# A change to a kernel

A Trainium2 kernel in raw Bass. Each change is traced through the code before it is run; then its result is given, and at the end why.

## The inputs

From the reference program:

~~~python
D_MODEL = 1024
BATCH = 1
SEQ = 512
DEPTH = 2
HEAD_DIM = 64
N_HEADS = D_MODEL // HEAD_DIM
A_KV_HEADS = 4
CMP_BLOCK = 32
CMP_STRIDE = 16
CMP_HIDDEN = 256
SEL_BLOCK = 64
N_SELECT = 16
WINDOW_A = 512
QUERY_BLOCK = 128
B_KV_HEADS = 2
WINDOW_B = 128
N_A_LAYERS = max(1, DEPTH // 2)
D_FF = 2816
CONV_WIDTH = 3
ROPE_THETA = 10000.0
EPS = 1e-6
NEG = -1e30
FORCE = 1e6
A_SPLIT = [N_HEADS * HEAD_DIM] + [A_KV_HEADS * HEAD_DIM] * 6 + [3 * N_HEADS]
A_IN_COLS = sum(A_SPLIT)
N_EVEN = (DEPTH + 1) // 2
N_ODD = DEPTH // 2
BLOCK = 128
A_HEADS = 8
A_KV_HEADS_2 = 2
A_GROUP = A_HEADS // A_KV_HEADS_2
A_HEAD_DIM = D_MODEL // 16
A_WINDOW = 128
A_WIDTH = A_HEADS * A_HEAD_DIM
A_KV_WIDTH = A_KV_HEADS_2 * A_HEAD_DIM
B_WIDTH = D_MODEL // 2
POOL_WINDOWS = (2, 4, 8, 16)
B_GROUPS = len(POOL_WINDOWS)
B_GROUP_DIM = B_WIDTH // B_GROUPS
EVEN_IN = A_WIDTH + 2 * A_KV_WIDTH + B_WIDTH
C_HEADS = 8
C_NOPE = 64
C_ROPE = 32
C_VDIM = 64
C_Q_RANK = D_MODEL // 4
D_BLOCKS = 8
def setup_inputs(seed=0):
    out = dict(first_inputs(seed))
    for name, value in second_inputs(seed + 1).items():
        if name != "x":
            out[name + "_2"] = value
    return out
def setup_inputs(seed=0):
    import zlib
    import numpy as np
    out = dict(_drawn_inputs(seed))
    spreads = {}
    factors = {'norm_attn': 5.98,
     'kv_norm': 8.0,
     'b_sinks': 13.401,
     'e_norm_mix_2': 4.47,
     'e_sink_2': 8.0,
     'e_pool_scale_2': 4.854,
     'o_norm_mix_2': 10.96,
     'o_g_cq_2': 42.315,
     'o_g_ckv_2': 47.186,
     'o_conv_b_2': 23.68,
     'o_lru_ba_2': 200.0,
     'o_lru_bx_2': 64.0,
     'final_norm_2': 23.195,
     'norm_mlp_2': 7.159}
    for name, (base, spread) in spreads.items():
        noise = np.random.default_rng([zlib.crc32(name.encode()), seed]).standard_normal(out[name].shape)
        drawn = base * np.exp(spread * noise) if base else spread * noise
        out[name] = jnp.asarray(drawn.astype(out[name].dtype))
    for name, factor in factors.items():
        out[name] = (out[name] * factor).astype(out[name].dtype)
    return out
~~~

## The kernel

This version passes the check below. Parts that the changes do not touch are left out, as marked.

~~~python
from contextlib import ExitStack
import numpy as np
import concourse.bass as bass
from concourse import mybir
F32 = mybir.dt.float32
F32R = mybir.dt.float32r
BF16 = mybir.dt.bfloat16
ALU = mybir.AluOpType
ACT = mybir.ActivationFunctionType
AX_X = mybir.AxisListType.X
P = 128
SEQ = 512
# ... lines 13 to 19 left out
THETA = 10000.0
# ... lines 21 to 23 left out
NSA_HEADS, NSA_GROUPS = 16, 4
CMP_STRIDE, CMP_BLOCK, CMP_HIDDEN = 16, 32, 256
CMP_N = SEQ // CMP_STRIDE
HALF_TOK = SEQ // 2
CMP_WIN = CMP_N - 1
# ... lines 29 to 34 left out
POOL_WINDOWS = (2, 4, 8, 16)
POOL_PAD = 8
POOL_LEN = SEQ + 2 * POOL_PAD
CHUNK = 8
LAYERS = ("nsa", "ffn", "swa", "ffn", "even", "mlp", "odd", "mlp")
PHASES = {
    "nsa": (("cmp_in", 2), ("k", 2), ("cmp_w1", 4), ("q", 3), ("gate", 1), ("q_last", 1), ("v", 2), ("out", 4)),
    "swa": (("q", 3), ("kv", 1), ("q_last", 1), ("out", 4)),
    "even": (("u", 2), ("kv", 1), ("q", 1), ("pool", 1), ("q_last", 1), ("out", 4)),
    "odd": (("xr", 2), ("cq", 1), ("gates0", 1), ("ckv", 1), ("xg0", 1), ("gates1", 1), ("xg1", 1), ("uq", 1),
            ("ukv", 1), ("out", 4)),
    "ffn": (("in0", 16), ("out0", 4), ("in2", 6), ("out1", 4), ("out2", 4)),
    "mlp": (("in0", 8), ("out0", 4), ("in2", 4), ("out1", 4), ("in3", 4), ("out2", 4), ("out3", 4)),
}
OUTER = {
    "ffn": {"out0": (8, 0, 8), "out1": (8, CHUNK, 16), "out2": (6, 0, 22)},
    "mlp": {"out0": (8, 0, 4), "out1": (8, CHUNK, 8), "out2": (8, 0, 12), "out3": (8, CHUNK, 16)},
}
INNER = {
    "ffn": {"in0": (0, 0), "in2": (0, 16)},
    "mlp": {"in0": (0, 0), "in2": (0, 8), "in3": (CHUNK, 12)},
}
LAST_PHASE = {"nsa": "out", "swa": "out", "even": "out", "odd": "out", "ffn": "out2", "mlp": "out3"}
HIGH_STEP, LOW_STEP = 6, 11
# ... lines 59 to 65 stand in the diff
    out, n = [], 0
    for kind in layers:
        out.append(n)
        n += amount.get(kind, 0)
    return out + [n]
def unit_plan(layers):
    first, n = [], 0
    for kind in layers:
        at = {}
        for name, count in PHASES[kind]:
            at[name] = n
            n += count
        first.append(at)
    return first, n
def vector_columns():
    at, n = {}, 0
    for name, cols in (
        ("norm_attn0", 8), ("norm_attn1", 8), ("norm_ffn0", 8), ("norm_ffn1", 8), ("kv_norm", 8),
        ("e_norm", 8), ("o_norm", 8), ("norm_mlp0", 8), ("norm_mlp1", 8), ("final1", 8), ("final", 8),
        ("pool_scale", 4), ("g_cq", 2), ("g_ckv", 1), ("conv_w", 16), ("conv_b", 4),
        ("lru_ba", 8), ("lru_bx", 8), ("lru_lam", 8),
        ("ffn_w0", 132), ("ffn_b0", 44), ("ffn_w1", 132), ("ffn_b1", 44), ("cmp_pos", 32), ("eps", 1), ("eps2", 1), ("fold", 8),
    ):
        at[name] = n
# ... lines 90 to 104 left out
        self.n = n + times * per
def rows_of(head):
    return slice(HD * (head % 2), HD * (head % 2) + HD)
def span(t, n=1):
    return slice(t * P, (t + n) * P)
def build_program(nc, d, layers=LAYERS):
    first, n_units = unit_plan(layers)
    L_END = len(layers)
    with ExitStack() as ctx:
        def sb(name, shape, dt=F32):
            return ctx.enter_context(nc.sbuf_tensor(name, shape, dt))
        def overlay(*groups, size, before=0):
            out = {}
            for group in groups:
                with ExitStack() as part:
                    if before:
                        part.enter_context(nc.sbuf_tensor(f"before_{group[0][0]}", [P, before // 4], F32))
                    for name, shape, dt in group:
                        out[name] = part.enter_context(nc.sbuf_tensor(name, shape, dt))
            if size:
                ctx.enter_context(nc.sbuf_tensor(f"region_{groups[0][0][0]}", [P, size // 4], F32))
            return out
        h = sb("h", [P, KD, SEQ])
        normal = overlay(
# ... lines 129 to 140 stand in the diff
        half_mid = CHUNK * 2 * SEQ * 4
        second = overlay(
            [("kdup", [P, NSA_GROUPS, 2, SEQ], F32), ("vall", [P, QT, 2, NSA_GROUPS, HD], F32),
             ("c_prob_t", [P, NSA_GROUPS, SEQ], F32)],
            [("kdup_", [P, NSA_GROUPS, 2, SEQ], F32), ("vall_", [P, QT, 2, NSA_GROUPS, HD], F32),
             ("kz", [P, 2, 2, SEQ], F32)],
            [("kd2", [P, 2, SEQ], F32), ("va2", [P, QT, 2, HD], F32), ("pool_s", [P, 2, POOL_LEN], F32),
             ("pool_u", [P, 2, POOL_LEN], F32), ("inv_cnt", [P, 4, SEQ], F32), ("kz2", [P, SEQ], F32),
             ("vz2", [P, SEQ], F32)],
            [("lru_x", [P, LRU_TILES, SEQ], F32), ("lru_g", [P, LRU_TILES, SEQ], F32),
             ("lru_ri", [P, 4, 2, SEQ], F32)],
            size=0, before=half_mid,
        )
        mids = overlay(
            [("mid", [P, 2 * CHUNK, 2, SEQ], F32R)],
            [("cmp_x", [P, 2, 2, 8, P], F32R), ("q_all", [P, 8, SEQ], F32)],
            [("below", [P, 4, SEQ], F32), ("q_even", [P, 4, SEQ], F32)],
            [("under_sq", [P, 6, SEQ], F32), ("lru_sq", [P, 2, SEQ], F32), ("lru_late", [P, 4, SEQ], F32)],
            size=2 * half_mid,
        )
        mid, cmp_x = mids["mid"], mids["cmp_x"]
        kdup, vall, kz, c_prob_t = (second[x] for x in ("kdup", "vall", "kz", "c_prob_t"))
        kd2, va2, pool_s, pool_u, inv_cnt, kz2, vz2 = (
            second[x] for x in ("kd2", "va2", "pool_s", "pool_u", "inv_cnt", "kz2", "vz2"))
        QUERY = {"nsa": mids["q_all"], "swa": mids["q_all"], "even": mids["q_even"]}
        lru_x, lru_g, lru_ri = (second[x] for x in ("lru_x", "lru_g", "lru_ri"))
        lru_sq = mids["lru_sq"]
        temps = overlay(
            [("prob", [P, 2, 2, SEQ], F32), ("prob_t", [P, 2, 2, SEQ], F32),
# ... lines 170 to 178 left out
            [("lru_early", [P, 4, SEQ], F32), ("xr_in", [P, 2, LEAD + SEQ + LEAD], F32), ("lat", [P, 3, SEQ], F32),
             ("lat_sq", [P, 3, SEQ], F32)],
            [("sq_all", [P, KD, SEQ], F32)],
            [("under_kr", [P, 4, SEQ], F32), ("kr_z", [P, SEQ], F32), ("kr_t", [P, SEQ], F32),
             ("mla_t", [P, 2, SEQ], F32)],
            [("p_", [P, 2, 2, SEQ], F32), ("pt_", [P, 2, 2, SEQ], F32), ("mla_v", [P, QT, MLA_HEADS, HD], F32)],
            size=24 * 1024 + 256,
        )
        prob, prob_t, rope_t, zq = (temps[x] for x in ("prob", "prob_t", "rope_t", "zq"))
        conv_in, conv_out, silu_a, ffn_y = (temps[x] for x in ("conv_in", "conv_out", "silu_a", "ffn_y"))
        relu_z, mlp_u = temps["relu_z"], temps["mlp_u"]
        cmp_f, kt, hid, cmp_a, kcz, kct = (temps[x] for x in ("cmp_f", "kt", "hid", "cmp_a", "kcz", "kct"))
        gate_z, pos_a, c_shift, c_prob = (temps[x] for x in ("gate_z", "pos_a", "c_shift", "c_prob"))
        sq_all = temps["sq_all"]
        xr_in, lat, lat_sq, mla_v = (temps[x] for x in ("xr_in", "lat", "lat_sq", "mla_v"))
        kr_z, kr_t, mla_t = (temps[x] for x in ("kr_z", "kr_t", "mla_t"))
        def decay(n):
            return (mids["lru_late"] if n >= 4 else temps["lru_early"])[:, n % 4, :]
        vec = sb("vec", [P, VEC_N])
        cos, sin = sb("cos", [P, SEQ]), sb("sin", [P, SEQ])
        rstd_b = sb("rstd_b", [P, SEQ])
        ident = sb("ident", [P, P])
        ident_b = sb("ident_b", [P, P], BF16)
# ... lines 202 to 208 stand in the diff
        w2v = sb("w2v", [P, 2, HD])
        cos_c, sin_c = sb("cos_c", [P, CMP_N]), sb("sin_c", [P, CMP_N])
        mask_c = sb("mask_c", [P, SEQ], BF16)
        shift = sb("shift", [P, P])
# ... lines 213 to 219 stand in the diff
        rstd_t = sb("rstd_t", [P, QT])
        rms_t = sb("rms_t", [P, QT])
        ones_col = sb("ones_col", [P, 1])
        warm = sb("warm", [P, 1])
        sinks = sb("sinks", [P, 24])
# ... lines 225 to 233 stand in the diff
        D = ctx.enter_context(nc.psum_tensor("D", [P, 4, SEQ], F32))
        X = ctx.enter_context(nc.psum_tensor("X", [P, 4, SEQ], F32))
        def sem(name):
            return ctx.enter_context(nc.semaphore(name))
        vec_in = sem("vec_in")
        idle_in = sem("idle_in")
        first_in = sem("first_in")
        first_high = sem("first_high")
        first_low = sem("first_low")
        last_half = sem("last_half")
        last_added = sem("last_added")
        h_gained = sem("h_gained")
        x_in = [sem(f"x_in{t}") for t in range(4)]
        consts_in = sem("consts_in")
        tables_in = sem("tables_in")
        counts_in = sem("counts_in")
        w_loaded = [sem("w_loaded0"), sem("w_loaded1")]
        w_high = sem("w_high")
        w_low = sem("w_low")
        w_used = sem("w_used")
        d_free = [sem("d_free0"), sem("d_free1")]
        xg_high = sem("xg_high")
        xg_low = sem("xg_low")
# ... lines 257 to 296 left out
        turned = sem("turned")
# ... lines 298 to 358 left out
        qpairs_before = totals(layers, {"nsa": 4, "swa": 4, "even": 2})
        late_before = totals(layers, {"nsa": 0, "swa": 1, "even": 1})
        krope_before = totals(layers, {"nsa": 2, "swa": 1, "even": 1})
        v_before = totals(layers, {"swa": 1, "even": 1})
        sinks_before = totals(layers, {k: TILES[k] * QT for k in SINK0})
        tables_before = totals(layers, {k: 1 for k in ROTARY})
        NAMES = {"nsa": ["norm_attn0"], "swa": ["norm_attn1"], "even": ["e_norm"], "odd": ["o_norm"],
# ... lines 366 to 368 left out
        def two_norms(norm):
            return 0 < norm < L_END and layers[norm] == "even"
# ... lines 371 to 374 left out
            return norm in (0, L_END)
        wide_before = [sum(wide_norm(m) for m in range(n)) for n in range(L_END + 1)]
        def last_units(l):
            return first[l][LAST_PHASE[layers[l]]]
        def x_norm(k):
            return xg[:, k, 0, :], xg[:, k, 1, :]
        def x_kv(k):
            return mid[:, CHUNK + k, 0, :], mid[:, CHUNK + k, 1, :]
        def x_mid(slot):
            return lambda k: (mid[:, slot + k, 0, :], mid[:, slot + k, 1, :])
        def attention_units(kind):
            return [(t, qt, branch) for t in range(TILES[kind]) for qt in range(QT)
                    for branch in range(BRANCHES[kind])]
        def key_blocks(kind, qt):
            first_block = {"nsa": 0, "swa": max(qt - 1, 0), "even": max(qt - 1, 0), "odd": 0}[kind]
            last_block = {"nsa": qt, "swa": qt, "even": min(qt + 1, QT - 1), "odd": QT - 1}[kind]
            return list(range(first_block, last_block + 1))
        def edge_masks(kind, qt):
            blocks = key_blocks(kind, qt)
            if kind == "nsa":
                return masks[:, 5 - len(blocks):5, :]
            if kind == "swa":
                return masks[:, 7 - len(blocks):7, :]
            if len(blocks) == 3:
# ... lines 399 to 407 stand in the diff
            return QUERY[kind][rows_of(o), t, span(qt)]
        def keys_of(kind, t, o, qt, branch):
            blocks = key_blocks(kind, qt)
            cols = span(blocks[0], len(blocks))
            if kind == "nsa":
                return kdup[rows_of(o), t // 2, branch, cols]
            if kind == "odd":
                return mla_kn[rows_of(o), t, cols]
            return kd2[rows_of(o), t // (TILES[kind] // 2), cols]
        def values_of(kind, t, o, block, branch):
            if kind == "nsa":
                return vall[:, block, branch, t // 2, :]
            if kind == "odd":
                return mla_v[:, block, 2 * t + o, :]
            return va2[:, block, t // (TILES[kind] // 2), :]
        def rotary_rows(t, o):
            return slice(HD * o + MLA_ROPE * (t % 2), HD * o + MLA_ROPE * (t % 2) + MLA_ROPE)
        def gate_of(t, o, qt, branch):
            c = 3 * (2 * t + o) + 1 + branch
            return gates[:, qt, c:c + 1]
        @block.sync
        def _(sp):
            sp.dma_start(vec[:], d["vec"]).then_inc(vec_in, 16)
            sp.dma_start(w_raw[0][:, 0:UNIT // 2], d["weights"][0, :, 0:UNIT // 2]).then_inc(first_in, 16)
# ... lines 432 to 435 left out
            for name, tile in (("ident", ident), ("ident_b", ident_b), ("perm", perm),
                               ("perm_m", perm_m), ("masks", masks), ("ones_col", ones_col),
# ... lines 438 to 457 left out
        def _(pe):
            def product(out, w, x, start, stop):
                for k, (a, b) in enumerate(((0, 0), (0, 1), (1, 0))):
                    last = nc.tensor.matmul(out, w[a], x[b], start=start and k == 0, stop=stop and k == 2)
                return last
            def unit_arrives(u, i=0):
                pe.wait_ge(w_low, u + 1 + 2 * i)
                if not isinstance(i, int) or u // 2 > 0:
                    pe.wait_ge(d_free[u % 2], u // 2 + i)
            def columns(s, c, n=P):
                return w_hi[s][:, c:c + n], w_lo[s][:, c:c + n]
            def project(u, x, outs=2, ks=KD, i=0, norm=None, middle=None, ends=False):
                if u == 0:
                    pe.wait_ge(first_low, 1)
                else:
                    unit_arrives(u, i)
                s = u % 2
                for o in range(outs):
                    if o == 1 and middle is not None:
                        middle()
                    if o == 1 and u == 0:
                        unit_arrives(u, i)
                    for k in range(ks):
                        if norm is not None and o == 0 and k % 2 == 0:
                            pe.wait_ge(xg_low, 4 * splits_before[norm] + k // 2 + 1)
                        last = product(D[:, 2 * s + o, :], columns(s, (o * ks + k) * P), x(k), k == 0, k == ks - 1)
# ... lines 484 to 492 stand in the diff
                if wide_norm(norm):
                    pe.wait_ge(sums_in, wide_before[norm] + 1)
                else:
                    pe.wait_ge(sq_done, norm - wide_before[norm] + 1)
                for t in range(QT):
                    last = nc.tensor.matmul(X[:, 3, t:t + 1], ssum[:, span(t)], ones_col[:, :],
                                            start=True, stop=True)
                if two_norms(norm):
                    pe.wait_ge(block_summed, 1)
                    for t in range(QT):
                        last = nc.tensor.matmul(X[:, 3, QT + t:QT + t + 1], sq_all[:, 0, span(t)], ones_col[:, :],
                                                start=True, stop=True)
                last.then_inc(ms_done, 1)
                pe.wait_ge(rstd_done, norm + 1)
                for t in range(QT):
                    last = nc.tensor.matmul(X[:, 2, span(t)], rstd_t[:, t:t + 1].to_broadcast([P, P]),
                                            ident[:, :], start=True, stop=True)
                if two_norms(norm):
                    for t in range(QT):
                        last = nc.tensor.matmul(X[:, 1, span(t)], block_rstd[:, t:t + 1].to_broadcast([P, P]),
                                                ident[:, :], start=True, stop=True)
                last.then_inc(rstd_x, 1)
                if norm == L_END:
                    for t in range(QT):
                        last = nc.tensor.matmul(X[:, 1, span(t)], rstd_t[:, t:t + 1].to_broadcast([P, P]),
                                                ident[:, :], start=True, stop=True)
                    last.then_inc(final_x, 1)
            def feed_forward(l, kind, at):
                for name, count in PHASES[kind]:
                    u0 = at[name]
                    if name in INNER[kind]:
                        done = 0
                        if name == "in0":
                            project(u0, x_norm, norm=l)
                            norm_sums(l)
                            project(u0 + 1, x_norm)
                            done = 2
                        with pe.Fori(0, (count - done) // 2) as i:
                            for j in range(2):
                                project(u0 + done + j, x_norm, i=i)
                    else:
                        ks, slot, units = OUTER[kind][name]
                        pe.wait_ge(mid_low, inner_before[l] + units)
# ... lines 536 to 542 stand in the diff
                                project(u0 + j, x_mid(slot), ks=ks, i=i)
            def scores(kind, unit, a):
                t, qt, branch = unit
                par, w = a % 2, len(key_blocks(kind, qt))
                alone = kind != "odd"
                for o in range(2):
                    last = nc.tensor.matmul(X[:, 2 * par + o, 0:w * P], query_of(kind, t, o, qt),
                                            keys_of(kind, t, o, qt, branch), start=True, stop=alone,
                                            skip_group_check=not alone)
                if kind == "odd":
                    for o in range(2):
                        rows = rotary_rows(t, o)
                        last = nc.tensor.matmul(X[:, 2 * par + o, :], mla_qr[rows, t // 2, span(qt)], mla_kr[rows, :],
                                                start=False, stop=True, skip_group_check=True)
                last.then_inc(scored, 1)
            def turn(kind, unit, a):
                for o in range(2):
                    for j in range(len(key_blocks(kind, unit[1]))):
                        last = nc.tensor.transpose(D[:, o, span(j)], probs(kind, a)[:, o, span(j)], ident[:, :])
                last.then_inc(turned, 1)
            def times_values(kind, unit, a, end):
                t, qt, branch = unit
                blocks = key_blocks(kind, qt)
                for j, b in enumerate(blocks):
# ... lines 567 to 573 left out
            def compressed_scores(l, g):
# ... lines 575 to 583 left out
                for qt in range(QT):
                    for n in range(2):
                        c = (2 * qt + n) * CMP_N
                        for side in range(2):
                            last = nc.tensor.matmul(X[:, 2 + side, c:c + CMP_N],
                                                    QUERY["nsa"][rows_of(side), 2 * g + n, span(qt)],
                                                    kc_all[rows_of(side), g, :], start=False, stop=True,
# ... lines 591 to 597 left out
            def compressed_values(t):
                for o in range(2):
                    r = slice(64 * o + CMP_N * (t % 2), 64 * o + CMP_N * (t % 2) + CMP_N)
                    nc.tensor.matmul(D[rows_of(o), 2 + t % 2, :], vc_all[r, t // 2, :], c_prob_t[r, t // 2, :],
                                     start=True, stop=False, skip_group_check=True)
            def attend(kind, l, u=None):
                units, a0 = attention_units(kind), units_before[l]
                count, per = len(units), QT * BRANCHES[kind]
                lag = LAG[kind]
                for s in range(count + lag + 1):
                    if s < count:
                        if kind == "swa" and units[s] == (6, 0, 0) or kind == "even" and units[s] == (2, 0, 0):
                            pe.wait_ge(q_ready, qpairs_before[l + 1])
                        if s >= 2 and kind == "odd":
# ... lines 612 to 625 left out
                    if 0 <= s - lag < count:
                        n = s - lag
                        pe.wait_ge(normed, a0 + n + 1)
                        if kind != "odd":
# ... lines 630 to 727 left out
            def nsa(l, at):
# ... lines 729 to 763 left out
                for g in range(NSA_GROUPS):
                    for quarter in range(4):
                        for o in range(2):
                            last = nc.tensor.matmul(X[quarter * CMP_N:(quarter + 1) * CMP_N, 3, g * HD:(g + 1) * HD],
                                                    hid[:, 1, o, g * CMP_N:(g + 1) * CMP_N], w2v[:, o, :],
                                                    start=o == 0, stop=o == 1, tile_position=(0, quarter * CMP_N))
# ... lines 770 to 780 left out
            def swa(l, at):
# ... lines 782 to 792 left out
                attend("swa", l, at["q_last"])
                attention_ends("swa", l)
                out_product(l, at)
            def even(l, at):
# ... lines 797 to 814 left out
                attend("even", l, at["q_last"])
                attention_ends("even", l)
# ... lines 817 to 831 left out
            def odd(l, at):
# ... lines 833 to 872 left out
                        last = product(D[:, 2 * (u % 2) + n % 2, :], columns(u % 2, (2 * n + k) * P),
                                       x_mid(0)(k), k == 0, k == 1)
                    last.then_inc(mla_out if n < 5 else w_used, 1)
                for j in range(2):
                    last = nc.tensor.matmul(X[:, j, :], perm_m[:, :], mla_qr[:, j, :], start=True, stop=True)
                last.then_inc(mla_rot, 1)
                u = at["ukv"]
                unit_arrives(u)
                pe.wait_ge(lat_low, 2)
                for n in range(8):
                    if n >= 2:
                        pe.wait_ge(mla_z, 5 + n - 1)
                    out = D[:, 2 * (u % 2) + n % 2, :]
                    if n < 4:
                        last = product(out, columns(u % 2, n * P), x_mid(0)(2), True, True)
                    else:
                        tokens = tuple(part[:, span(n - 4)] for part in x_mid(0)(2))
                        last = product(out, tokens, columns(u % 2, 4 * P, SEQ), True, True)
                    last.then_inc(mla_out if n < 7 else w_used, 1)
                pe.wait_ge(mla_ready, 2)
                pe.wait_ge(d_free[u % 2], u // 2 + 1)
                attend("odd", l)
                pe.wait_ge(yd_low, 4)
                attention_ends("odd", l)
# ... lines 897 to 903 stand in the diff
                else:
                    programs[kind](l, first[l])
            norm_sums(L_END)
        @block.scalar
        def _(act):
            act.wait_ge(vec_in, 16)
            load_now = vec[:, VEC["eps"]:VEC["eps"] + 1]
            nc.scalar.activation(warm[:, :], load_now, ACT.Copy)
            steps = Steps()
            def copy(out, in_, **more):
                return nc.scalar.activation(out, in_, ACT.Copy, **more)
            def split_high(u, i=0, n=UNIT):
                act.wait_ge(w_loaded[u % 2], 16 * (u // 2 + 1 + i))
                if not isinstance(i, int) or u >= 2:
                    act.wait_ge(w_used, u - 1 + 2 * i)
                copy(w_hi[u % 2][:, 0:n], w_raw[u % 2][:, 0:n]).then_inc(w_high, 1)
            def high_piece(u, piece):
                if piece == 0:
                    act.wait_ge(w_loaded[u % 2], 16 * (u // 2 + 1))
                    act.wait_ge(w_used, u - 1)
                ins = copy(w_hi[u % 2][:, piece * SEQ:(piece + 1) * SEQ], w_raw[u % 2][:, piece * SEQ:(piece + 1) * SEQ])
                if piece == 3:
                    ins.then_inc(w_high, 1)
            def used(u, i=0):
                act.wait_ge(w_used, u + 1 + 2 * i)
            def gain_high(l, t):
                if layers[l] == "swa":
# ... lines 931 to 1060 left out
            def attend(kind, l, u_out):
                units, a0 = attention_units(kind), units_before[l]
                count, per = len(units), QT * BRANCHES[kind]
                lag = LAG[kind]
                for s in range(count + lag + 2):
                    if kind == "nsa" and s in (4, 7):
                        compressed_copy(s // 3 + 1, D[:, 3, :])
                    if 0 <= s - lag < count:
                        a = a0 + s - lag
                        w = len(key_blocks(kind, units[s - lag][1])) * P
                        act.wait_ge(turned, a + 1)
# ... lines 1072 to 1074 left out
                    if 0 <= s - EXP_LAG[kind] < count:
# ... lines 1076 to 1082 left out
                        if kind == "odd" and s >= 2:
                            act.wait_ge(turned, a - 1)
                        for o in range(2):
                            x = X[:, 2 * (a % 2) + o, 0:w] if kind == "odd" else p[:, o, 0:w]
                            ins = nc.scalar.activation(p[:, o, 0:w], x, ACT.Exp, bias=neg_max[:, c + o:c + o + 1],
                                                       scale=1.0 if kind == "odd" else -1.0,
                                                       accum_out=row_sum[:, c + o:c + o + 1])
# ... lines 1090 to 1094 left out
                    if kind == "odd" and s in (4, 8, 9):
# ... lines 1096 to 1119 left out
            def nsa(l, at):
# ... lines 1121 to 1181 left out
                for g in range(NSA_GROUPS):
# ... lines 1183 to 1198 left out
            def swa(l, at):
# ... lines 1200 to 1213 left out
                attend("swa", l, at["out"])
                last_phase(l)
            def even(l, at):
# ... lines 1217 to 1238 left out
                attend("even", l, at["out"])
                last_phase(l)
            def odd(l, at):
# ... lines 1242 to 1358 left out
                attend("odd", l, at["out"])
# ... lines 1360 to 1369 left out
            programs = {"nsa": nsa, "swa": swa, "even": even, "odd": odd}
# ... lines 1371 to 1380 left out
        def _(dve):
            steps = Steps()
            nc.vector.memset(idle_x[:, :], 0.0).then_inc(idle_in, 1)
# ... lines 1384 to 1404 left out
            def gain_low(l, t):
                dve.wait_ge(xg_high, 4 * splits_before[l] + 1 + t)
                if layers[l] == "swa":
# ... lines 1408 to 1626 left out
            def scale_unit(kind, l, units, n):
# ... lines 1628 to 1631 left out
                nc.vector.reciprocal(inv_sum[:, c:c + 2], row_sum[:, c:c + 2]).then_inc(inverted, 1)
                dve.wait_ge(inverted, a + 1)
                for o in range(2 if kind == "odd" else 1):
                    p = probs(kind, a)[:, o, 0:w]
                    inv = inv_sum[:, c + o:c + o + 1]
                    if kind == "nsa":
                        ins = nc.vector.tensor_scalar(p, p, inv, gate_of(t, o, qt, branch), ALU.mult, ALU.mult)
                    else:
                        ins = nc.vector.tensor_scalar(p, p, inv, None, ALU.mult)
                ins.then_inc(normed, 1)
            def attend(kind, l, u_out, n_late=None, u_late=None):
                units, a0 = attention_units(kind), units_before[l]
                count, per = len(units), QT * BRANCHES[kind]
                lag = LAG[kind]
                for s in range(count + lag + 2):
                    if kind in SINK0 and s in (2, 4, 5):
                        late_rotary(kind, l, n_late, u_late, (2, 4, 5).index(s))
                    if kind == "nsa" and s in (2, 4):
                        compressed_norm(s // 2 + 1)
                    if kind != "odd" and 0 <= s - 2 < count:
                        scale_unit(kind, l, units, s - 2)
                    if s < count:
                        a = a0 + s
                        b, c, w = 2 * (a % 2), pair_of(a), len(key_blocks(kind, units[s][1])) * P
                        dve.wait_ge(scored, a + 1)
                        if kind == "odd":
# ... lines 1658 to 1665 stand in the diff
                                    head = SINK0[kind] + 2 * units[s][0] + o
                                    least = sinks[:, head:head + 1]
                                blocks = "p (m k) -> p m k"
                                ins = nc.vector.tensor_tensor_reduce(
                                    probs(kind, a)[:, o, 0:w].rearrange(blocks, k=P),
                                    X[:, b + o, 0:w].rearrange(blocks, k=P), edge_masks(kind, units[s][1]),
                                    -1.0, least, ALU.add, ALU.min, neg_max[:, c + o:c + o + 1])
                        ins.then_inc(maxed, 1)
                    if kind == "odd" and 0 <= s - 1 < count:
                        scale_unit(kind, l, units, s - 1)
                    if s >= lag + 2 and (s - lag - 2) % per == per - 1:
                        t = (s - lag - 2) // per
                        dve.wait_ge(ao_high, tiles_before[l] + t + 1)
                        low(mid[:, t, 1, :], D[:, 2 + t % 2, :], mid[:, t, 0, :]).then_inc(ao_low, 1)
                    if kind == "odd":
                        recurrence_step(s)
                    if LOW_STEP <= s < LOW_STEP + 8:
                        low_piece(u_out + (s - LOW_STEP) // 4, (s - LOW_STEP) % 4)
            def query_rotary(kind, l, n, pair):
                two, scale = [P, 2, SEQ], HD ** -0.5
                dve.wait_ge(q_rot, qpairs_before[l] + n + 1)
                nc.vector.scalar_tensor_tensor(zq[:, :, :], zq[:, :, :], scale, cos[:, :].unsqueeze(1).to_broadcast(two),
                                               ALU.mult, ALU.mult)
# ... lines 1689 to 1707 left out
            def compressed_max(g):
                buf = g % 2
                view = X[:, 2:4, 0:HALF_TOK].rearrange("p s (n c) -> p s n c", c=CMP_N)
# ... lines 1711 to 1713 left out
                shifted = c_shift[:, buf].rearrange("p (t s n c) -> p s t n c", t=QT, s=2, c=CMP_N)
                for side in range(2):
                    ins = nc.vector.tensor_tensor(
                        shifted[:, side], view[:, side].rearrange("p (t n) c -> p t n c", t=QT),
                        top[:, side].rearrange("p (t n) -> p t n", t=QT).unsqueeze(3).to_broadcast([P, QT, 2, CMP_N]),
                        ALU.subtract)
                ins.then_inc(c_shifted, 1)
            def compressed_norm(g):
                buf = g % 2
                prob_c = c_prob[:, buf].rearrange("p (n c) -> p n c", c=CMP_N)
# ... lines 1724 to 1731 left out
                nc.vector.tensor_tensor(prob_c, prob_c, c_inv[:, buf].unsqueeze(2).to_broadcast([P, 16, CMP_N]),
# ... lines 1733 to 1742 left out
            def nsa(l, at):
# ... lines 1744 to 1752 left out
                for kv in range(2):
# ... lines 1754 to 1757 left out
                    for side in range(2):
                        for odd_tok in range(2):
                            r = rows_of(side)
                            out = cmp_f[rows_of(odd_tok), kv].rearrange("p k (g c) -> p g c k", c=CMP_N)
                            ins = nc.vector.tensor_tensor(
# ... lines 1763 to 1765 left out
                                .to_broadcast([HD, 2, CMP_N, 8]), ALU.mult)
# ... lines 1767 to 1791 left out
                shape = [P, NSA_GROUPS, CMP_N]
                nc.vector.tensor_tensor(kct[:, 0, :].rearrange("p (g c) -> p g c", c=CMP_N),
                                        kcz[:, :].rearrange("p (g c) -> p g c", c=CMP_N),
                                        cos_c[:, :].unsqueeze(1).to_broadcast(shape), ALU.mult)
                link(nc.vector.tensor_tensor(kct[:, 1, :].rearrange("p (g c) -> p g c", c=CMP_N),
                                             X[:, 2, P:2 * P].rearrange("p (g c) -> p g c", c=CMP_N),
                                             sin_c[:, :].unsqueeze(1).to_broadcast(shape), ALU.mult))
                nc.vector.tensor_tensor(kc_all[:, :, :].rearrange("p g c -> p (g c)"), kct[:, 0, :], kct[:, 1, :],
# ... lines 1800 to 1817 left out
            def swa(l, at):
# ... lines 1819 to 1824 left out
                for n in range(3):
                    split_low((q + 2, at["kv"], at["q_last"])[n])
                    query_rotary("swa", l, n, n % 2)
                key_rotary(l, 2)
                attend("swa", l, at["out"], 3, at["q_last"])
                last_phase(l)
            def even(l, at):
# ... lines 1832 to 1879 left out
                query_rotary("even", l, 0, 0)
                attend("even", l, at["out"], 1, at["q_last"])
                last_phase(l)
            def odd(l, at):
# ... lines 1884 to 1980 left out
                attend("odd", l, at["out"])
                last_phase(l)
            def lru_constants():
# ... lines 1984 to 1987 left out
                size, e, s2, z, z2, p, top, rest = lru_work
                nc.vector.scalar_tensor_tensor(size, lam, -1.0, lam, ALU.mult, ALU.max).then_inc(lru_abs, 1)
# ... lines 1990 to 2012 left out
            programs = {"nsa": nsa, "swa": swa, "even": even, "odd": odd}
# ... lines 2014 to 2029 left out
        def _(pool):
# ... lines 2031 to 2033 left out
                pool.wait_ge(pool_step, steps.tick())
            def add_squares(t):
                link(nc.gpsimd.tensor_tensor(sq[:, :], h[:, t, :], h[:, t, :], ALU.mult))
                return nc.gpsimd.tensor_tensor(ssum[:, :], ssum[:, :], sq[:, :], ALU.add)
            def squares_of_last_phase(l):
                u0 = last_units(l)
                pool.wait_ge(ms_done, l + 1)
                link(nc.gpsimd.memset(ssum[:, :], 0.0))
                with pool.Fori(0, 2) as i:
                    steps.enter(i, 8)
                    for j in range(2):
                        pool.wait_ge(d_free[(u0 + j) % 2], (u0 + j) // 2 + 1 + i)
                        for k in range(2):
                            link(add_squares(4 * i + 2 * j + k))
                    steps.leave(2)
                nc.gpsimd.tensor_scalar(ssum[:, :], ssum[:, :], 1.0, None, ALU.mult).then_inc(sq_done, 1)
            def attend(kind, l):
                units, a0 = attention_units(kind), units_before[l]
                count = len(units)
                if kind in SINK0:
                    pool.wait_ge(sinks_negated, 1)
                    pool.wait_ge(w_used, first[l]["q_last"] + 1)
                for s in range(count + 1):
                    if kind in SINK0 and s < count:
# ... lines 2058 to 2071 stand in the diff
                        pool.wait_ge(normed, a + 1)
                        ins = nc.gpsimd.tensor_tensor(p, p, inv.to_broadcast([P, w]), ALU.mult)
                        ins.then_inc(second_normed, 1)
            def inner_low(kind, m, slot, i=0):
                pool.wait_ge(mid_high, m + 1 + 2 * i)
                if kind == "ffn":
                    out, x, high = mid[:, slot + 2 * i, 1, :], ffn_y[:, buf, :], mid[:, slot + 2 * i, 0, :]
                else:
                    s = bass.ds(slot + 4 * i, 2)
                    out, x, high = mid[:, s, 1, :], mlp_u[:, buf], mid[:, s, 0, :]
                nc.gpsimd.tensor_tensor(out, x, high.bitcast(F32), ALU.subtract).then_inc(mid_low, 1)
            for l, kind in enumerate(layers):
                at = first[l]
                if kind in INNER:
                    for name, count in PHASES[kind]:
                        if name not in INNER[kind]:
                            continue
                        slot, before = INNER[kind][name]
                        with pool.Fori(0, count // 2) as i:
                            for j in range(2):
                                m = inner_before[l] + before + j
                                buf = (conv_before[l] + before + j if kind == "ffn" else at[name] + j) % 2
                                inner_low(kind, m, slot + j * (1 if kind == "ffn" else 2), i)
                if kind in LAG and kind != "odd":
# ... lines 2096 to 2105 left out
def pack_weights(x, layers):
    units = []
    def add(*parts):
        unit = np.zeros((P, UNIT), np.float32)
# ... lines 2110 to 2120 left out
    for kind in layers:
        if kind == "nsa":
# ... lines 2123 to 2132 left out
            gate = np.zeros((DM, P), np.float32)
# ... lines 2134 to 2140 left out
        elif kind == "swa":
# ... lines 2142 to 2146 left out
        elif kind == "even":
# ... lines 2148 to 2155 left out
        elif kind == "odd":
# ... lines 2157 to 2159 left out
            def gate_blocks(t0):
                for t in (t0, t0 + 1):
                    for way in range(2):
                        for name in ("o_lru_wa_2", "o_lru_wx_2"):
                            m = np.zeros((P, P), np.float32)
# ... lines 2165 to 2207 left out
    add(np.zeros((P, UNIT), np.float32))
    return np.stack(units)
def pack_vectors(x):
# ... lines 2211 to 2222 left out
    out = np.zeros((P, VEC_N), np.float32)
# ... lines 2224 to 2231 left out
def constants():
    def table(dim, pos, rows, first_row, sign=False):
        half = dim // 2
        inv = np.float32(THETA) ** (-np.arange(half, dtype=np.float32) / np.float32(half))
        ang = pos.astype(np.float32)[None, :] * inv[:, None]
        out = []
        for fn in (np.cos, np.sin):
            t = np.zeros((P, len(pos)), np.float32)
# ... lines 2240 to 2243 left out
    def swap(rows, first_row, dim, out_shape):
        m = np.zeros(out_shape, np.float32)
# ... lines 2246 to 2256 left out
    c["cos_c"], c["sin_c"] = table(HD, np.arange(CMP_N) * CMP_STRIDE + CMP_BLOCK - 1, P, 0)
# ... lines 2258 to 2264 left out
    c["masks"] = np.where(seen, 0.0, NEG).astype(bf16)
    t = tokens.reshape(QT, P).T[:, :, None, None]
    end = np.arange(CMP_N) * CMP_STRIDE + CMP_BLOCK - 1
    seen = np.broadcast_to((end[None, None, None, :] <= t) & (np.arange(CMP_N) < CMP_N - 1), (P, QT, 2, CMP_N))
# ... lines 2269 to 2273 left out
    c["shift"] = ((row // CMP_N == col // CMP_N) & (row == col + 1)).astype(np.float32)
    c["pick"] = np.zeros((4, 2, P), np.float32)
# ... lines 2276 to 2303 left out
~~~

## The check

Each version is built for the chip and then run in the instruction-level simulator with its race detector on. The run must end, and the outputs must be finite and agree with the reference within bounds. A version can fail by a data race, a semaphore race, a deadlock, NaN or inf, wrong values, a read of memory that it has not written, or a refusal by the build. The simulator fills memory that was never written with NaN and refuses most reads of bytes that still belong to an earlier tile.

## Change 1, to the kernel above

~~~diff
--- before.py
+++ after.py
@@ -59,7 +59,7 @@
 TILES = {"nsa": 8, "swa": 8, "even": 4, "odd": 4}
 BRANCHES = {"nsa": 2, "swa": 1, "even": 1, "odd": 1}
 EXP_LAG = {"nsa": 1, "swa": 1, "even": 1, "odd": 0}
-LAG = {"nsa": 3, "swa": 3, "even": 3, "odd": 2}
+LAG = {"nsa": 4, "swa": 4, "even": 4, "odd": 2}
 SINK0 = {"swa": 0, "even": NSA_HEADS}
 ROTARY = ("nsa", "swa", "even", "odd")
 def totals(layers, amount):
@@ -129,12 +129,12 @@
             [("xg", [P, KD, 2, SEQ], F32R)],
             [("mla_qn", [P, 4, SEQ], F32), ("mla_qr", [P, 2, SEQ], F32), ("mla_kn", [P, 4, SEQ], F32),
              ("mla_kr", [P, SEQ], F32)],
-            [("under_prob", [P, 8, SEQ], F32), ("prob_4", [P, 4, 2, SEQ], F32)],
+            [("under_prob", [P, 4, SEQ], F32), ("prob_6", [P, 6, 2, SEQ], F32)],
             size=KD * 2 * SEQ * 4,
         )
         xg = normal["xg"]
         mla_qn, mla_qr, mla_kn, mla_kr = (normal[x] for x in ("mla_qn", "mla_qr", "mla_kn", "mla_kr"))
-        prob_4 = normal["prob_4"]
+        prob_6 = normal["prob_6"]
         w_raw = [sb(f"w_raw{s}", [P, UNIT]) for s in range(2)]
         w_hi = [sb(f"w_hi{s}", [P, UNIT], F32R) for s in range(2)]
         w_lo = [sb(f"w_lo{s}", [P, UNIT], F32R) for s in range(2)]
@@ -202,7 +202,6 @@
         perm = sb("perm", [P, P])
         perm_m = sb("perm_m", [P, P])
         masks = sb("masks", [P, 7, P], BF16)
-        idle_x = sb("idle_x", [P, 2 * P], BF16)
         ssum = sb("ssum", [P, SEQ])
         sq = sb("sq", [P, SEQ])
         w2k = sb("w2k", [P, 2, P])
@@ -213,7 +212,8 @@
         pick = sb("pick", [4, 2, P])
         gates = sb("gates", [P, QT, 3 * NSA_HEADS])
         lru_work = [gates[:, k // 4, 8 * (k % 4):8 * (k % 4) + 8] for k in range(8)]
-        kc_all = sb("kc_all", [P, NSA_GROUPS, CMP_N])
+        early = overlay([("idle_x", [P, 2 * P], BF16)], [("kc_all", [P, NSA_GROUPS, CMP_N], F32)], size=NSA_GROUPS * CMP_N * 4)
+        idle_x, kc_all = early["idle_x"], early["kc_all"]
         small = overlay([("pos_x", [P, 64 + P], F32R)], [("vc_all", [P, NSA_GROUPS, HD], F32)], size=NSA_GROUPS * HD * 4)
         pos_x, vc_all = small["pos_x"], small["vc_all"]
         c_max, c_sum, c_inv = (sb(f"c_{x}", [P, 2, 16]) for x in ("max", "sum", "inv"))
@@ -225,9 +225,9 @@
         two_sums = sb("two_sums", [P, 2 * QT])
         two_rms = sb("two_rms", [P, 2 * QT])
         block_rstd = sb("block_rstd", [P, QT])
-        neg_max = sb("neg_max", [P, 8])
-        row_sum = sb("row_sum", [P, 8])
-        inv_sum = sb("inv_sum", [P, 8])
+        neg_max = sb("neg_max", [P, 16])
+        row_sum = sb("row_sum", [P, 16])
+        inv_sum = sb("inv_sum", [P, 16])
         lru_c = sb("lru_c", [P, 3, 8])
         lat_r = sb("lat_r", [P, 8])
         has_cmp = sb("has_cmp", [P, 1])
@@ -399,9 +399,9 @@
                 return masks[:, 0:5:2, :]
             return masks[:, 3:5, :] if blocks[0] == qt else masks[:, 0:2, :]
         def probs(kind, a):
-            return prob[:, a % 2] if kind == "odd" else prob_4[:, a % 4]
+            return prob[:, a % 2] if kind == "odd" else prob_6[:, a % 6]
         def pair_of(a):
-            return 2 * (a % 4)
+            return 2 * (a % 8)
         def query_of(kind, t, o, qt):
             if kind == "odd":
                 return mla_qn[rows_of(o), t, span(qt)]
@@ -484,9 +484,9 @@
                     if ends and o == 0:
                         last.then_inc(last_half, 1)
                 last.then_inc(w_used, 1)
-            def keep_busy(n):
+            def keep_busy(n, zeros):
                 for _ in range(n):
-                    nc.tensor.matmul(X[:, 0, 0:2 * P], idle_x[:, 0:P], idle_x[:, :], start=True, stop=True)
+                    nc.tensor.matmul(X[:, 0, 0:2 * P], zeros[:, 0:P], zeros, start=True, stop=True)
             def norm_sums(norm):
                 if norm == 0:
                     pe.wait_ge(consts_in, 16 * N_CONST)
@@ -536,7 +536,7 @@
                         if l + 1 == L_END and name == LAST_PHASE[kind]:
                             for n in range(4):
                                 project(u0 + n, x_mid(slot), ks=ks, ends=n == 3)
-                            keep_busy(20)
+                            keep_busy(20, masks[:, 1:3, :].rearrange("p m k -> p (m k)"))
                             continue
                         with pe.Fori(0, 2) as i:
                             for j in range(2):
@@ -897,7 +897,7 @@
                 out_product(l, at)
             programs = {"nsa": nsa, "swa": swa, "even": even, "odd": odd}
             pe.wait_ge(idle_in, 1)
-            keep_busy(56)
+            keep_busy(56, idle_x[:, :])
             for l, kind in enumerate(layers):
                 if kind in INNER:
                     feed_forward(l, kind, first[l])
@@ -1658,8 +1658,8 @@
                             ins = nc.vector.tensor_reduce(neg_max[:, c:c + 2], X[:, b:b + 2, 0:w], AX_X, ALU.max,
                                                           negate=True)
                         else:
-                            if s >= 4:
-                                dve.wait_ge(turned, a - 3)
+                            if s >= 6:
+                                dve.wait_ge(turned, a - 5)
                             for o in range(2):
                                 least = NEG_FIRST
                                 if kind in SINK0:
@@ -2058,14 +2058,14 @@
                         a, (t, qt, _) = a0 + s, units[s]
                         w = len(key_blocks(kind, qt)) * P
                         head = SINK0[kind] + 2 * t
-                        if s >= 4:
-                            pool.wait_ge(turned, a - 3)
-                        nc.gpsimd.tensor_copy(prob_4[:, a % 4, :, w:w + 1],
+                        if s >= 6:
+                            pool.wait_ge(turned, a - 5)
+                        nc.gpsimd.tensor_copy(prob_6[:, a % 6, :, w:w + 1],
                                               sinks[:, head:head + 2].unsqueeze(2)).then_inc(sink_in, 1)
                     if s >= 1:
                         a, (t, qt, branch) = a0 + s - 1, units[s - 1]
                         c, w = pair_of(a) + 1, len(key_blocks(kind, qt)) * P
-                        p, inv = prob_4[:, a % 4, 1, 0:w], inv_sum[:, c:c + 1]
+                        p, inv = prob_6[:, a % 6, 1, 0:w], inv_sum[:, c:c + 1]
                         if kind == "nsa":
                             pool.wait_ge(inverted, a + 1)
                             link(nc.gpsimd.tensor_tensor(inv, inv, gate_of(t, 1, qt, branch), ALU.mult))
~~~

### Trace

1. Diff hunks in order.
- `LAG` goes 3→4 for nsa, swa and even; odd keeps 2.
- The overlay in `normal` becomes `under_prob` [P,4,SEQ] plus `prob_6` [P,6,2,SEQ], over the bytes of `xg`.
- The separate `idle_x` goes; `idle_x` and `kc_all` now share one overlay region, `early`.
- `neg_max`, `row_sum`, `inv_sum` go from 8 to 16 columns.
- `probs` uses `a % 6`, `pair_of` uses `2 * (a % 8)`.
- `keep_busy` takes its operand: the last call reads `masks[:, 1:3, :]`, the first `idle_x`.
- The DVE reuse wait becomes `s >= 6`, `turned >= a - 5`.
- The Pool reuse wait changes alike, and Pool indexes `prob_6[:, a % 6]`.

2. Sizes. `under_prob` is 4·512·4 = 8192 B and `prob_6` is 6·2·512·4 = 24576 B, together 32768. The region is `KD * 2 * SEQ * 4` = 8·2·512·4 = 32768, an exact fit. `idle_x` is 256·2 = 512 B, `kc_all` is 4·32·4 = 512 B, and the region is `NSA_GROUPS * CMP_N * 4` = 512. The statistics grow by 3·32 = 96 B and a separate 512 B tensor goes, so the total shrinks by 416 B. Space is not at risk.

3. Newly covered bytes. The old probabilities began at 16 KiB, which is `xg` k = 4..7; the new ones begin at 8 KiB, k = 2..7. Could a reader of k = 2,3 be outside the old ordering? `project` with `x_norm` reads k = 0..7 in each output, so its last pass reads k = 2,3 before k = 4..7. Its `w_used` increment sits on the final matmul. DVE's first write to a slot follows `dve.wait_ge(scored, a + 1)`; Pool's follows `pool.wait_ge(w_used, first[l]["q_last"] + 1)` in swa and even, and `pool.wait_ge(normed, a + 1)` in nsa. The exact place of the q_last projection is left out, but a projection that had ended for k = 7 had ended for k = 2. The mla tensors in the same region belong to odd, which uses `prob`, not `prob_6`. The next layer's split of `xg` comes after the attention. The wider coverage adds no unordered pair in the printed lines.

4. Slot reuse on DVE. At nsa, a0 = 0: a = 0..5 use slots 0..5 without a wait. At s = 6, slot 0 is reused with `turned >= 1`, so unit 0's transposes are complete. At s = 5, slot 5 is fresh. For swa a0 = 64, first slot 64 % 6 = 4; a = 70 has slot 4 and waits `turned >= 65`, unit 64. For swa's last, a = 95, slot 5, the wait is `turned >= 90`, unit 89, also slot 5. For even a0 = 96, slot 0; a = 102 waits 97. The transposes are the last readers of a probability slot, and they follow `normed`. Sound.

5. Pool. The sink copy for a waits `turned >= a - 5` from s = 6, the same unit as DVE. It writes column w, at most 384 for even (three blocks) and 256 for swa, inside 512, and DVE writes 0..w-1, so the two do not overlap. Sources and operands are SBUF, legal for GpSimd.

6. Statistics pairs. `pair_of` gives 0..14, so columns reach 15 of 16. Unit a reuses the pair of a-8. By then `turned >= a - 5` has passed at DVE, so unit a-8 was exponentiated, inverted, and scaled by both engines. ACT writes `row_sum` for unit s-1 after waiting for unit s-4 to be turned, which is later than unit (s-1)-8. No overlap remains.

7. Does the longer lag close a cycle? The suspicion is at a middle step, s = 10. ACT waits for the turn of unit 6. PE turns unit 6 at step 10, after scores(10), which needs X pair 0 released by the max of unit 8. DVE's step 8 first scales unit 6, which needs ACT's exponent of unit 6 from ACT step 7, already issued. DVE step 8 waits `turned` for unit 2, turned at PE step 6. Pool scales unit 6 in its step 7, whose reuse wait is for unit 1. None of these edges leads back to ACT's wait at s = 10. Early trips: ACT reaches its first turned wait at s = 4, by when it has exponentiated units 0..2, and unit 0 needs only the first. This closes.

8. Output tiles in D banks 2 and 3. For swa, per = 4: DVE takes tile 0 at `(s - 6) % 4 == 3`, s = 9. Tile 2, the next user of bank 2, begins its values no earlier than PE step 8 + 4 = 12. DVE step 9 needs scored for no unit beyond 9, so there is room, by the same spacing as lag 3 gave, since both ends move by one. The loops run to `count + lag + 2` on ACT and DVE: 22 steps for even, so the last tile falls at s = 21, and LOW_STEP + 7 = 18 fits.

9. Fixed step numbers for nsa: `compressed_copy` at ACT s = 4 and 7 reads `D[:, 3, :]`. After the copy at s = 7, bank 3 is next taken by tile 1, whose first unit is 8, not before PE step 8 + 4 = 12. The lag moved that later by one, so that copy has more room. DVE's late rotary at 2, 4, 5 precedes or meets turns that are also later than before. PE's matching lines are left out; the shift only moves turns and values away from them.

10. `idle_x` under `kc_all`. DVE's memset writes `idle_x`, and PE reads it in 56 matmuls after `idle_in`. `kc_all` is written in nsa as `kct` sums, where `kct` read `X[:, 2, P:2 * P]`, a PE product issued after those 56. The Trainium skill's TensorE page says that matmuls start and complete in program order, so that product's completion covers the idle reads. The sum's output pattern covers all P rows and all 128 columns of `kc_all`, so no idle bytes are left to its readers.

11. The last `keep_busy(20, ...)`. Are `masks[:, 1:3]` zeros, since the table holds NEG? The nsa query block 3 uses `masks[:, 1:5, :]`, whose blocks 0, 1, 2 are fully visible and only the fourth is diagonal. So 1 and 2 are all 0.0. The dtype is BF16 and the merged pattern is a contiguous [128, 256], with a 128-column stationary part. PE waited on `consts_in` in `norm_sums(0)`, so the bytes have landed. The output `X[:, 0, 0:256]` is as before, in one bank.

12. Weighing. No fault follows from the printed lines. The riskiest new access is the DVE write of slot a % 6 into the bytes of `xg` k = 2,3; it is closed by `scored`, with reuse closed by `turned >= a - 5`. What remains is an unprinted line bound to the old lag. The forecast is that it passes.

Verdict before the run: it passes the check (chance of passing: 86 in 100).

### Result

The version passed the check. It also gave the right result on a Trainium2 chip.

## Why change 1 passed

A near version read memory that it had not written, or went out of bounds:

~~~text
RuntimeError: Attempt to read data for sbuf tensor idle_x (id: 104) accessed memory that's potentially conflicting with
  - kc_all (line 123, 
~~~

From that version to this one:

~~~diff
--- before.py
+++ after.py
@@ -485,7 +485,7 @@
                         last.then_inc(last_half, 1)
                 last.then_inc(w_used, 1)
-            def keep_busy(n):
+            def keep_busy(n, zeros):
                 for _ in range(n):
-                    nc.tensor.matmul(X[:, 0, 0:2 * P], idle_x[:, 0:P], idle_x[:, :], start=True, stop=True)
+                    nc.tensor.matmul(X[:, 0, 0:2 * P], zeros[:, 0:P], zeros, start=True, stop=True)
             def norm_sums(norm):
                 if norm == 0:
@@ -537,5 +537,5 @@
                             for n in range(4):
                                 project(u0 + n, x_mid(slot), ks=ks, ends=n == 3)
-                            keep_busy(20)
+                            keep_busy(20, masks[:, 1:3, :].rearrange("p m k -> p (m k)"))
                             continue
                         with pe.Fori(0, 2) as i:
@@ -898,5 +898,5 @@
             programs = {"nsa": nsa, "swa": swa, "even": even, "odd": odd}
             pe.wait_ge(idle_in, 1)
-            keep_busy(56)
+            keep_busy(56, idle_x[:, :])
             for l, kind in enumerate(layers):
                 if kind in INNER:
~~~

The easiest place to break is the new `early` overlay. `idle_x` (256 BF16 columns, 512 B) and `kc_all` (4·32 F32, 512 B) share the same bytes per partition, so `idle_x` may be read only before `kc_all` is written. The first read, `keep_busy(56, idle_x[:, :])`, is issued before any layer. DVE writes `kc_all` from `kct`, one half of which reads the later PE product `X[:, 2, P:2 * P]`. The Trainium skill's TensorE page says that matmuls complete in program order, so the 56 idle reads are over by then.

The other call runs in the last layer's last phase, long after `kc_all` has been written. `keep_busy(20, masks[:, 1:3, :].rearrange("p m k -> p (m k)"))` keeps it off the shared bytes. In the near version both calls read `idle_x`. Its message names a read of `idle_x` conflicting with `kc_all`. That is the call of 20: the call of 56 precedes `kc_all`, and the version that passed still makes it on `idle_x`, while only the call of 20 reads other bytes. The message names the tensors, not the instruction. The deciding rule, that most reads of bytes that still belong to another tensor are refused, is the check's, and this refusal appears in the message. Before the change `idle_x` had its own `sb` allocation, which protected the same call. No run shows the near version on a chip.

The trace in hindsight. The forecast was right. Steps 10 and 11 decided it: one orders the 56 idle reads before `kc_all`, the other follows the last call onto `masks`. Neither says that the last call had to leave `idle_x`, and step 12 ranks the slot writes as riskiest instead.

Step 6 is false where it says "By then `turned >= a - 5` has passed at DVE": that wait stands in the `else` branch under `if s >= 6`, so it is absent for odd and for each layer's first six units. Step 9 is false where it lists DVE's late rotary at 2, 4, 5 among the fixed steps for nsa: that call stands under `if kind in SINK0`, so it belongs to swa and even, and DVE's fixed steps that only nsa has are `compressed_norm` at s = 2 and 4.

Steps 3, 7 and 9 rest partly on left-out lines: the q_last projection, PE's order within a step, and when `compressed_values` takes bank 3. The pass settles those doubts for the simulated run, and the chip gave the right result.

To carry over. When a long-lived tensor is overlaid, to save space, on another that is not written again, list every reader of the old name to the end of the program, filler matmuls included, and check that each comes before the new owner's first write or reads other bytes.
